# A change to a kernel

A Trainium2 kernel in raw Bass for eight cores. Each change is traced through the code before it is run; then its result is given, and at the end why.

## The inputs

From the reference program:

~~~python
D_MODEL = 2048
BATCH = 8
SEQ = 2048
DEPTH = 1
N_META = 16
D_RNN = D_MODEL
N_RNN_BLOCKS = 8
RNN_BLOCK = D_RNN // N_RNN_BLOCKS
CONV_WIDTH = 4
LRU_C = 8.0
LRU_MIN_RAD = 0.9
LRU_MAX_RAD = 0.999
HEAD_DIM = 64
N_Q_HEADS = D_MODEL // HEAD_DIM
N_KV_HEADS = N_Q_HEADS // 8
GROUP = N_Q_HEADS // N_KV_HEADS
D_ATTN = N_Q_HEADS * HEAD_DIM
D_KV = N_KV_HEADS * HEAD_DIM
WINDOW = 128
BLOCK = 128
ROPE_THETA = 10000.0
NEG_INF = -1e30
N_BRANCHES = 2
LN_EPS = 1e-5
DEEPNORM_ALPHA = (2.0 * DEPTH) ** 0.25
DEEPNORM_BETA = (8.0 * DEPTH) ** -0.25
OFF_GR = D_RNN
OFF_Q = 2 * D_RNN
OFF_K = OFF_Q + D_ATTN
OFF_V = OFF_K + D_KV
OFF_GA = OFF_V + D_KV
OFF_G = OFF_GA + D_ATTN
D_IN = OFF_G + N_BRANCHES * D_MODEL
kernel_name = "hybrid_rglru_swa_sink_gated_merge"
def setup_inputs(seed: int = 0) -> dict:
    key = jax.random.key(seed)
    ks = jax.random.split(key, 24)
    f32 = jnp.float32
    nrm = lambda k, shape, scale: jax.random.normal(k, shape, f32) * scale
    u = jax.random.uniform(ks[12], (DEPTH, D_RNN), f32, LRU_MIN_RAD, LRU_MAX_RAD)
    s_rad = u ** (1.0 / LRU_C)
    lru_lambda = jnp.log(s_rad) - jnp.log1p(-s_rad)
    return {
        "x": jax.random.normal(ks[0], (BATCH, SEQ, D_MODEL), f32),
        "meta_tokens": nrm(ks[1], (N_META, D_MODEL), 1.0),
        "ln_emb_g": 1.0 + nrm(ks[2], (D_MODEL,), 0.01),
        "ln_emb_b": nrm(ks[3], (D_MODEL,), 0.01),
        "w_in": nrm(ks[4], (DEPTH, D_MODEL, D_IN), D_MODEL ** -0.5),
        "b_in": nrm(ks[5], (DEPTH, D_IN), 0.01),
        "conv_w": nrm(ks[6], (DEPTH, CONV_WIDTH, D_RNN), CONV_WIDTH ** -0.5),
        "conv_b": nrm(ks[7], (DEPTH, D_RNN), 0.01),
        "w_ra": nrm(ks[8], (DEPTH, N_RNN_BLOCKS, RNN_BLOCK, RNN_BLOCK), RNN_BLOCK ** -0.5),
        "b_ra": nrm(ks[9], (DEPTH, D_RNN), 0.01),
        "w_ri": nrm(ks[10], (DEPTH, N_RNN_BLOCKS, RNN_BLOCK, RNN_BLOCK), RNN_BLOCK ** -0.5),
        "b_ri": nrm(ks[11], (DEPTH, D_RNN), 0.01),
        "lru_lambda": lru_lambda,
        "sinks": nrm(ks[13], (DEPTH, N_Q_HEADS), 0.5),
        "w_rnn_out": nrm(ks[14], (DEPTH, D_RNN, D_MODEL), D_RNN ** -0.5 * DEEPNORM_BETA),
        "w_attn_out": nrm(ks[15], (DEPTH, D_ATTN, D_MODEL), D_ATTN ** -0.5 * DEEPNORM_BETA),
        "w_o": nrm(ks[16], (DEPTH, D_MODEL, D_MODEL), D_MODEL ** -0.5 * DEEPNORM_BETA),
        "b_o": nrm(ks[17], (DEPTH, D_MODEL), 0.01),
        "ln_g": 1.0 + nrm(ks[18], (DEPTH, D_MODEL), 0.01),
        "ln_b": nrm(ks[19], (DEPTH, D_MODEL), 0.01),
    }
~~~

## The kernel

This version passes the check below. Parts that the changes do not touch are left out, as marked.

~~~python
import contextlib
import numpy as np
import ml_dtypes
import concourse.bass as bass
import concourse.mybir as mybir
from concourse.bass_utils import run_bass_kernel_spmd
F32 = mybir.dt.float32
BF16 = mybir.dt.bfloat16
AF = mybir.ActivationFunctionType
ALU = mybir.AluOpType
D = 2048
SEQ = 2048
NMETA = 16
NT = 1024
OFF_GR, OFF_Q, OFF_K, OFF_V, OFF_GA, OFF_G = 2048, 4096, 6144, 6400, 6656, 8704
D_IN = 12800
LN_EPS = 1e-5
ALPHA = 2.0 ** 0.25
RING = 4
MOVES = 12
KW = 128 + NT
BASE, END = 20608, 229368
TQ, TK, TGA, TGR, TMG = 32, 48, 50, 16, 66
CHUNKS = [((NMETA, 512), (NMETA + 512, 512)), ((0, 512), (512, 512))]
CHUNKS_M = [((0, 348), (348, 346), (694, 346)), ((0, 512), (512, 512))]
OFFS = (NMETA, 0)
class Signal:
    def __init__(self, sem, counts):
        self.sem = sem
        self.counts = counts
        self.n = 0
    def step(self, key, by=1):
        self.n += by
        self.counts[key] = self.n
        return by
    def at(self, key):
        return self.counts[key] if self.counts else 1
class Once:
    def __init__(self, e):
        self.e = e
        self.upto = {}
    def wait_ge(self, signal, key):
        v = signal.at(key)
        if v > self.upto.get(id(signal), 0):
            self.upto[id(signal)] = v
            self.e.wait_ge(signal.sem, v)
class Plan:
    def __init__(self):
        self.steps = []
        self.bank = {}
        self.slot = {}
        self.slot_before = {}
# ... lines 53 to 61 left out
        for ps in range(2):
            self.one(ps)
    def add(self, *step):
        self.steps.append(step)
    def use(self, b):
        self.clock += 1
        self.used[b] = self.clock
    def z(self, key, tile=None):
        b = min(self.zpool, key=lambda i: self.used[i])
        self.use(b)
        self.bank[key] = b
        if tile is not None:
            self.last_group[tile] = key
        self.add("z", key, tile)
    def s(self, key):
        self.sc += 1
        b = 3 + self.sc % 3
        self.use(b)
        self.bank[key] = b
    def w(self, tile, wide=False):
        i = self.wc % RING
        self.wc += 2 if wide else 1
        self.slot[tile] = i
        self.slot_before[tile] = [t for t in self.in_slot[i:i + 1 + wide] if t is not None]
        self.in_slot[i:i + 1 + wide] = [tile] * (1 + wide)
        self.add("w", tile)
    def number(self, what, key):
        n = self.nth.get(what, 0)
        self.nth[what] = n + 1
        self.nth[what, key] = n
    def move(self, key):
        if key[1] == "q":
            self.number("move", key)
        self.add("move", key)
    def rope(self, key, part):
        if part == 0:
            self.number("rope", key)
            early = [k for k in self.ropes if k[0] == key[0]] if key[1] == "k" or key[2] == 0 else None
            self.buf[key] = len(early) % 6 if early is not None else len(self.ropes) % 2
            self.buf_before[key] = ([k for k in self.ropes if self.buf[k] == self.buf[key]] or [None])[-1]
            self.ropes.append(key)
        self.add("rope", key, part)
        if part == 2:
            self.move(key)
    def one(self, ps):
        items = []
        pace = [0.0]
        def item():
            if items:
                items.pop(0)()
        def drain():
            while items:
                item()
        def pump():
            if not items and self.zpool == [0, 1]:
                self.zpool = [0, 1, 2, 6, 7]
            pace[0] += 0.57 if len(items) > 15 else (0.7, 0.72)[ps]
            while pace[0] >= 1.0:
                pace[0] -= 1.0
                item()
        def q_tiles(kh, p):
            for a in range(2):
                self.w((ps, "q", kh, p, a))
        def q_chunk(kh, p, c):
            for a in range(2):
                self.z((ps, "q", kh, p, c, a), (ps, "q", kh, p, a))
                self.rope((ps, "q", kh, p, c), a)
                if a == 1:
                    self.rope((ps, "q", kh, p, c), 2)
                ga_step()
                pump()
        def k_tiles():
            for a in range(2):
                self.w((ps, "k", a))
        def k_group(c, a):
            self.z((ps, "k", c, a), (ps, "k", a))
            self.rope((ps, "k", c), a)
            if a == 1:
                self.rope((ps, "k", c), 2)
        def k_chunk(c):
            for a in range(2):
                k_group(c, a)
        def v_block(b):
            self.z((ps, "v", b), (ps, "v"))
            self.add("v", (ps, "v", b))
        def attend(t):
            self.zpool = [0, 1]
            if t < 32:
                self.add("scores", (ps, t // 8, t % 8))
            if t > 0:
                self.add("weighted", (ps, (t - 1) // 8, (t - 1) % 8))
            if t < 32:
                self.add("mask", (ps, t // 8, t % 8))
            if t > 0:
                self.add("heads", (ps, (t - 1) // 8, (t - 1) % 8))
        waiting = [[], []]
        def ga_step(key=None):
            for k in waiting[1]:
                self.add("silu3", k)
            waiting[1] = waiting[0]
            for k in waiting[0]:
                self.add("silu2", k)
            waiting[0] = []
            if key is not None:
                self.add("silu1", key)
                waiting[0] = [key]
        def ga_tile(j, pieces=[]):
            tile = (ps, "ga", j)
            self.w(tile)
            for c in range(2):
                key = (ps, "ga", j, c)
                self.z(key, tile)
                self.number("ga", key)
                ga_step(key)
                pump()
                for piece in pieces[:2]:
                    conv(*piece)
                del pieces[:2]
        def xr_chunks(ft):
            self.add("halo", (ps, ft))
            tile = (ps, "xr", ft)
            self.w(tile)
            def one(c):
                key = (ps, "xr", ft, c)
                self.z(key, tile)
                self.add("xr", key)
                ga_step()
                pump()
            return [lambda c=c: one(c) for c in range(len(CHUNKS_M[ps]))]
        def xr_tile(ft):
            for f in xr_chunks(ft):
                f()
        def conv(ft, *parts):
            for part in parts or range(5):
                self.add("conv", (ps, ft), part)
# ... lines 197 to 218 left out
        def gr_tile(ft):
            tile = (ps, "gr", ft)
            self.w(tile)
            for c in range(2):
                key = (ps, "gr", ft, c)
                self.z(key, tile)
                self.number("gr", key)
                self.add("gr", key)
        def mg_chunks(which, c):
            tile = (ps, "mg", which, c)
            self.w(tile)
            def one(h):
                self.z((ps, "mg", which, c, h), tile)
                self.add("mg", (ps, "mg", which, c, h))
            return [lambda h=h: one(h) for h in range(2)]
        def y_tile(which, c):
            tile = (ps, "y", which, c)
            self.w(tile)
            for h in range(2):
                key = (ps, "y", which, c, h)
                self.z(key, tile)
                self.add("y", key)
# ... lines 241 to 255 left out
                if 10 <= s <= 17:
                    self.add("emb", s - 10)
                    if s - 8 < 8:
                        self.add("x_again", (ps, "e", s - 8))
            w0 = 20 if ps == 0 else 12
            if w0 <= s < w0 + 8:
                self.add("wo", (ps, (s - w0) // 4, (s - w0) % 4))
        def turn(step):
            if ps == 0 and 13 <= step <= 20:
                self.add("emb_turn", step - 13)
        self.zpool = [0, 1, 2, 6, 7] if ps == 0 else [0, 1, 2, 3, 4, 5, 6, 7]
        if ps == 0:
            self.add("start", 0)
            self.add("stats", 0)
            self.add("root", 0)
            self.add("normal", 0)
            self.add("stats", 1)
            self.add("root", 1)
            self.add("normal", 1)
            self.add("stats", 2)
            for bi in range(9):
                for g in range(3):
                    self.s((ps, "t", bi, g))
                    self.add("turn", (bi, g))
                self.add("leave", (bi, 0))
                if 1 <= bi < 8:
                    self.add("root", bi + 1)
                if bi + 2 < 9:
                    self.add("normal", bi + 2)
                if bi + 3 < 9:
                    self.add("stats", bi + 3)
                self.add("leave", (bi, 1))
                self.add("leave", (bi, 2))
                if bi >= 3:
                    v_block(bi - 3)
                self.s((ps, "t", bi, 3))
                self.add("turn", (bi, 3))
                self.add("leave", (bi, 3))
                if bi == 0:
                    self.add("meta_h", 0)
                if bi == 3:
                    self.z((ps, "vm"), (ps, "v"))
                    self.add("vm", (ps, "vm"))
                if bi == 3:
                    self.add("tables", 0)
                    k_tiles()
                if bi == 6:
                    q_tiles(0, 0)
                if bi >= 7:
                    k_group(0, bi - 7)
            self.zpool = [0, 1, 2, 3, 4, 5, 6, 7]
            v_block(6)
            v_block(7)
            v_block(8)
            k_chunk(1)
            self.add("consts", 0)
            self.add("fixed", 0)
            q_chunk(0, 0, 0)
            k_chunk(2)
            q_chunk(0, 0, 1)
            self.add("values", 0)
            q_tiles(0, 1)
            q_chunk(0, 1, 0)
            q_chunk(0, 1, 1)
            self.add("carry", 0)
        else:
# ... lines 322 to 402 left out
        def out(tb, cg):
            self.z((ps, "o", tb, cg))
            self.add("o", (ps, "o", tb, cg))
# ... lines 406 to 408 left out
        for tb in range(3):
            out(tb, 2)
            out(tb, 3)
            self.add("final", (ps, tb))
            if ps == 0 and tb == 0:
                self.add("h_again", 0)
        for tb in range(3, 8):
# ... lines 416 to 418 left out
def build_program():
    plan = Plan()
    counts = {}
    emit(plan, counts)
    return emit(plan, counts)
def emit(plan, counts):
    nc = bass.Bass("TRN2", target_bir_lowering=False)
    def din(name, shape, dt=F32):
        return nc.dram_tensor(name, list(shape), dt, kind="ExternalInput").ap()
# ... lines 428 to 446 left out
    out_d = nc.dram_tensor("out", [SEQ, D], F32, kind="ExternalOutput").ap()
    r_d = nc.dram_tensor("r_s", [SEQ, D], F32, kind="Internal").ap()
    ht_d = nc.dram_tensor("ht_s", [128, 16, NT], BF16, kind="Internal").ap()
    sbuf = nc.alloc_sbuf_tensor_at("s_all", [128, (END - BASE) // 4], F32, offset=BASE)[:]
    def sb(shape, dt, off):
        n = int(np.prod(shape)) * (2 if dt == BF16 else 4)
        assert BASE <= off and off + n <= END and off % 32 == 0, (off, n)
        w0, cnt = (off - BASE) // 4, int(np.prod(shape))
        v = sbuf[:, w0:w0 + (n + 3) // 4]
# ... lines 456 to 464 left out
    def bump(shape, dt):
        n = int(np.prod(shape)) * (2 if dt == BF16 else 4)
        t = sb(shape, dt, top[0])
        top[0] += (n + 31) // 32 * 32
        return t
    cst = bump([516], F32)
    cstb = bump([704], BF16)
    cln = bump([160], F32)
    identf, ge_c, be_c = cln[:, 0:128], cln[:, 128:144], cln[:, 144:160]
    bin_c, convw, convb = cst[:, 0:100], cst[:, 100:164], cst[:, 164:180]
    hbra, hbri, lam, bv_bc = cst[:, 180:196], cst[:, 196:212], cst[:, 212:228], cst[:, 228:484]
# ... lines 476 to 484 left out
    rs_all = bump([17], F32)
    stats = [bump([4, 6], F32) for i in range(2)]
    sums = [bump([4, 6], F32) for i in range(3)]
    smean = [bump([4], F32) for i in range(2)]
    KTP = bump([4, 128], BF16)
    VtP = bump([2, 4, 64], BF16)
    KM = bump([4, 64], BF16)
    VM = bump([4, 64], BF16)
# ... lines 493 to 502 left out
    FE = F0 + (END - F0) // 32 * 32
    regs = [HT0, OG0]
    HT = [sb([16, NMETA + NT], BF16, HT0), sb([16, NT], BF16, OG0)]
    OG = [sb([16, NT], BF16, OG0), sb([16, NT], BF16, HT0)]
    AT = sb([16, NT], BF16, AT0)
    MX = sb([16, NT], BF16, MX0)
# ... lines 509 to 519 left out
    KT = sb([4, KW], BF16, F0 + 20736)
    Vt = sb([10, 4, 64], BF16, F0 + 29952)
    PT = [[sb([2, 512], BF16, F0 + 35072 + 4096 * i + 2048 * j) for j in range(2)] for i in range(2)]
    lts = [sb([512], F32, F0 + 43264), sb([512], F32, F0 + 18688)]
    KX = sb([4, 8, 192], BF16, AT0)
    MKX = sb([4, 8, 128], BF16, AT0 + 12288)
    VX = [sb([8, 4, 64], BF16, AT0 + 20480 + 4096 * i) for i in range(2)]
    ogt = sb([512], F32, F0 + 16640)
    WX = NMETA + NT
    xr = sb([2, 3 + WX], F32, MX0)
    xc = sb([2, WX], F32, MX0 + 8352)
    xcb = sb([2, WX], BF16, MX0 + 16672)
    s1b = [sb([512], F32, MX0 + 20832 + 2048 * i) for i in range(2)]
    tr = [sb([WX], F32, MX0 + 24928), sb([WX], F32, F0 + 4160)]
    ti = [sb([WX], F32, F0 + 8320 * i) for i in range(2)]
    a2 = sb([2, WX], F32, F0 + 4160 * 3)
    tAB = [sb([NT], F32, FE - 8192), sb([NT], F32, FE - 4096)]
    G2, B2 = sb([D], F32, F0), sb([D], F32, F0 + 8192)
    xj = [sb([D], F32, F0 + 16384 + 8192 * i) for i in range(2)]
    hj = sb([D], BF16, F0 + 32768)
    wo01 = sb([2, 16, 512], BF16, F0)
    wo23 = [sb([2, 16, 512], BF16, regs[i]) for i in range(2)]
    ry = [sb([D], F32, AT0 + 8192 * i) for i in range(3)]
    LG, LB = sb([D], F32, AT0 + 24576), sb([D], F32, FE - 8192)
    psum = nc.alloc_psum_tensor("ps", [128, 4096], F32)[:]
    BK = [psum[:, 512 * i:512 * i + 512] for i in range(8)]
    SM, SX = psum[:, 1024:2048], psum[:, 2048:3072]
    with contextlib.ExitStack() as st:
        def signal(name):
            return Signal(st.enter_context(nc.semaphore(name)), counts.setdefault(name, {}))
        pe_z = signal("pe_dense_done")
        pe_t = signal("pe_turned")
        pe_s = signal("pe_scores_done")
        pe_o = signal("pe_heads_done")
        act_root = signal("act_root")
        act_h = signal("act_h_written")
        act_z = signal("act_dense_read")
        act_p = signal("act_probabilities")
        act_r = signal("act_reciprocal")
        act_silu = signal("act_silu")
        act_gate = signal("act_gate")
        act_decay = signal("act_decay")
        act_const = signal("act_const")
        act_stg = signal("act_stage_full")
        dve_init = signal("dve_init")
        dve_stat = signal("dve_stats")
        dve_norm = signal("dve_normal")
        dve_v = signal("dve_v_written")
        dve_rope = signal("dve_rope")
        dve_mask = signal("dve_masked")
        dve_head = signal("dve_heads_out")
        dve_silu = signal("dve_silu")
        dve_carry = signal("dve_carry")
        dve_conv = signal("dve_conv")
        dve_u = signal("dve_u")
        dve_scan = signal("dve_scan")
        dve_gr = signal("dve_rnn_out")
        dve_y = signal("dve_merged")
        dve_res = signal("dve_residual")
        dve_emb = signal("dve_embedded")
        dve_o = signal("dve_output")
        x_in = [signal(f"x_in{i}") for i in range(4)]
        c_in = {n: signal("in_" + n) for n in ("cln", "sink", "cst", "cstb", "cos0", "sin0", "cos1", "sin1", "wvf", "gain", "bias", "shift")}
        w_in = [signal(f"w_in{i}") for i in range(RING)]
        wg_in = [signal(f"wg_in{i}") for i in range(2)]
# ... lines 585 to 594 left out
        def move_of(key):
            return keys_in[key[0]][key[2]] if key[1] == "k" else moved[plan.nth["move", key] % MOVES]
        def x_block(bi):
            if bi == 0:
                return meta_d, NMETA, 0, 16
            b = bi - 1
            return x_d[b * 128:b * 128 + 128, :], 128, NMETA + b * 128, b
        def wide_v(ps):
            return wv_f if ps == 0 else wv2[plan.slot[1, "v"] // 2]
        def wait_weights(w, tile):
            if tile == (0, "v"):
                w.wait_ge(c_in["wvf"], 0)
            else:
                w.wait_ge(w_in[plan.slot[tile]], tile)
        def k_chunk_of(ps, token):
            return [i for i, (a, n) in enumerate(CHUNKS_M[ps]) if a <= token + OFFS[ps] < a + n][0]
        def move_keys(w, e, key):
            ps = key[0]
            sig, d = move_of(key), ab[plan.buf[key]]
            cs, n = CHUNKS_M[ps][key[2]]
            c1 = 128 + cs - OFFS[ps]
            w.wait_ge(dve_rope, key + (5,))
            if ps == 1:
                w.wait_ge(pe_z, (0, "o", 7, 3))
            for kh in range(4):
                for a in range(2):
                    for half in range(2):
                        r0 = half * 64 + a * 32
                        e.dma_start(out=KT[r0:r0 + 32, kh, c1:c1 + n], in_=d[kh * 32:kh * 32 + 32, a, 0:n]).then_inc(sig.sem, sig.step(key, 16))
        def tensor_program(e):
            w = Once(e)
            freed = {}
            def h_ready(ps, c1, kc):
                if ps == 0:
                    bi = max(0, (c1 - NMETA + 127) // 128)
                    w.wait_ge(act_h, (bi, 3))
                elif kc % 4 == 0:
                    w.wait_ge(h_in[kc // 4], 0)
            def take(b):
                for signal_, key in freed.get(b, ()):
                    w.wait_ge(signal_, key)
            def dense(key, tile):
                ps, kind = key[:2]
                b = plan.bank[key]
                bank = BK[b]
                if kind in ("q", "k", "ga", "xr", "gr", "mg"):
                    c = key[-2] if kind in ("q", "k") else key[-1]
                    cs, n = (CHUNKS_M if kind in ("k", "xr") else CHUNKS)[ps][c]
                    wt = wz[plan.slot[tile]]
                    wait_weights(w, tile)
                    take(b)
                    for kc in range(16):
                        h_ready(ps, cs + n, kc)
                        mm = e.matmul(bank[:, 0:n], lhsT=wt[:, kc, :], rhs=HT[ps][:, kc, cs:cs + n], start=kc == 0, stop=kc == 15)
                    mm.then_inc(pe_z.sem, pe_z.step(key))
                    if kind in ("q", "k"):
                        freed[b] = [(dve_rope, key + ("sin",))]
                    else:
                        freed[b] = [{"ga": (dve_silu, key + (1,)), "gr": (dve_gr, key + (2,))}.get(kind, (act_z, key))]
                elif kind == "y":
                    which, c, h = key[2:]
                    wt, src = wz[plan.slot[tile]], (AT, OG[ps])[which]
                    wait_weights(w, tile)
                    take(b)
                    if which:
                        w.wait_ge(dve_silu, (ps, "ga", 15, 1, 4))
                    else:
                        w.wait_ge(dve_gr, (ps, "gr", 15, 1, 2))
                    for kc in range(16):
                        mm = e.matmul(bank, lhsT=wt[:, kc, :], rhs=src[:, kc, 512 * h:512 * h + 512], start=kc == 0, stop=kc == 15)
                    mm.then_inc(pe_z.sem, pe_z.step(key))
                    freed[b] = [(dve_y, key)]
                elif kind == "v":
                    blk = key[2]
# ... lines 669 to 672 left out
                    take(b)
                    for kc in range(16):
                        h_ready(ps, c1, kc)
                        mm = e.matmul(bank[r0:r0 + t1 - t0, 0:256], lhsT=HT[ps][:, kc, c0:c1], rhs=wide_v(ps)[:, kc, :], start=kc == 0, stop=kc == 15)
                    mm.then_inc(pe_z.sem, pe_z.step(key))
                    freed[b] = [(dve_v, key)]
                elif kind == "vm":
                    wait_weights(w, tile)
                    w.wait_ge(dve_carry, "meta_h")
                    take(b)
                    for kc in range(16):
                        mm = e.matmul(bank[0:80, 0:256], lhsT=hTm[:, kc, :], rhs=wide_v(ps)[:, kc, :], start=kc == 0, stop=kc == 15)
                    mm.then_inc(pe_z.sem, pe_z.step(key))
                    freed[b] = [(dve_v, key)]
                else:
                    tb, cg = key[2:]
                    wo = wo01[:, cg] if cg < 2 else wo23[ps][:, cg - 2]
                    take(b)
                    for kc in range(16):
                        w.wait_ge(dve_y, (ps, "mx", kc, tb // 4))
                        if kc % 4 == 0:
                            w.wait_ge(wo_in[kc // 4], (ps, cg, kc // 4))
                        mm = e.matmul(bank, lhsT=MX[:, kc, tb * 128:tb * 128 + 128], rhs=wo[:, kc, :], start=kc == 0, stop=kc == 15)
                    mm.then_inc(pe_z.sem, pe_z.step(key))
                    freed[b] = [(dve_o, key)]
            for kind, *rest in plan.steps:
                key = rest[0]
                if kind == "z":
                    dense(key, rest[1])
                elif kind == "turn":
                    bi, g = key
                    n = x_block(bi)[1]
                    b = plan.bank[0, "t", bi, g]
                    w.wait_ge(c_in["cln"], 0)
                    w.wait_ge(dve_norm, (bi, 2))
                    take(b)
                    for j in range(4):
                        kc = 4 * g + j
                        mm = e.transpose(out=BK[b][:, j * 128:j * 128 + n], in_=xn[bi % 3][0:n, kc * 128:kc * 128 + 128], identity=identf[0:n, 0:n])
                    mm.then_inc(pe_t.sem, pe_t.step((bi, g)))
                    freed[b] = [(act_h, (bi, g))]
                elif kind == "scores":
                    ps, kh, n = key
                    q, q0 = Qg[kh % 2], n * 128
                    for p in range(2):
                        mk = (ps, "q", kh, p, n // 4)
                        w.wait_ge(move_of(mk), mk)
                    for c in range(len(CHUNKS_M[ps])):
                        w.wait_ge(move_of((ps, "k", c)), (ps, "k", c))
                    w.wait_ge(dve_carry, ("keys", ps))
                    w.wait_ge(act_const, ("meta keys", ps))
                    for half in range(2):
                        r0 = 64 * half
                        take(2 + half)
                        e.matmul(BK[2 + half].rearrange("p (a b) -> p a b", a=4), lhsT=KT[r0:r0 + 64, kh, q0 + 64:q0 + 192], rhs=q[r0:r0 + 64, :, q0:q0 + 128],
                                 start=True, stop=True).then_inc(pe_s.sem, pe_s.step(key + ("m",)))
                        freed[2 + half] = [(act_p, key + (0,))]
                    for j in range(2):
                        for half in range(2):
                            r0 = 64 * half
                            take(4 + half)
                            mm = e.matmul(BK[4 + half].rearrange("p (a b) -> p a b", a=4)[:, :, 64 * j:64 * j + 64],
                                          lhsT=KX[r0:r0 + 64, kh, n, 64 * (1 - j):64 * (1 - j) + 128],
                                          rhs=q[r0:r0 + 64, :, q0 + 64 * j:q0 + 64 * j + 64], start=True, stop=True)
                    mm.then_inc(pe_s.sem, pe_s.step(key + ("x",)))
                    for half in range(2):
                        freed[4 + half] = [(act_p, key + (1,))]
                elif kind == "weighted":
                    ps, kh, n = key
# ... lines 742 to 748 left out
                    for b, den in ((7, 1), (6, 0)):
                        take(b)
                        for half in range(2):
                            e.matmul(BK[b][64 * half:64 * half + 64, :], lhsT=(sum_m0 if alone else sum_m) if den else Vt[:, n + 1, kh, :], rhs=pm[:, half, :],
                                     start=True, stop=False)
                        for j in range(2):
                            for half in range(2):
                                mm = e.matmul(BK[b][64 * half:64 * half + 64, :].rearrange("p (a b) -> p a b", a=4)[:, :, 64 * j:64 * j + 64],
                                              lhsT=(sum_x1 if j else sum_x00 if alone else sum_x0) if den else VX[j][:, n, kh, :],
                                              rhs=px[:, half, :, 64 * j:64 * j + 64], start=False, stop=j == 1)
                        mm.then_inc(pe_o.sem, pe_o.step((ps, kh, n, den)))
                    freed[7] = [(act_r, (ps, kh, n, 0))]
                    freed[6] = [(dve_head, (ps, kh, n, 1))]
                elif kind == "gate":
                    ps, _, ft, gi, c = key
                    nb, f2 = ft // 2, ft % 2
                    cs, n = CHUNKS_M[ps][c]
                    b = plan.bank[key]
                    w.wait_ge(wg_in[nb % 2], (ps, nb))
                    w.wait_ge(dve_conv, (ps, 2 * nb + 1))
                    take(b)
                    for kc in range(2):
                        mm = e.matmul(BK[b][:, 0:n], lhsT=wg[nb % 2][:, gi, kc, f2 * 128:f2 * 128 + 128], rhs=xcb[:, kc, cs:cs + n], start=kc == 0, stop=kc == 1)
                    mm.then_inc(pe_s.sem, pe_s.step(key))
                    freed[b] = [(act_gate, key)]
                elif kind == "emb_turn":
                    w.wait_ge(dve_emb, (key, "h"))
                    for g in range(2):
                        take(6 + g)
                        v = BK[6 + g].bitcast(BF16)
                        for j in range(8):
                            mm = e.transpose(out=v[:, j * 128:j * 128 + 128], in_=hj[:, (8 * g + j) * 128:(8 * g + j + 1) * 128], identity=identb)
                        mm.then_inc(pe_t.sem, pe_t.step(("emb", key, g)))
                        freed[6 + g] = [(act_stg, (key, g))]
        def scalar_program(e):
            w = Once(e)
            loaded = [""]
            def table(name):
                if loaded[0] != name:
                    loaded[0] = name
                    e.preload_act_table_set(name)
            for kind, *rest in plan.steps:
                key = rest[0]
                if kind == "root":
                    n, slot = x_block(key)[1], x_block(key)[3]
                    table("sqrt_and_others")
                    w.wait_ge(dve_init, "eps")
                    w.wait_ge(dve_stat, (key, 4))
                    e.activation(out=rs_all[0:n, slot:slot + 1], in_=mv_all[0:n, slot, 1:2], func=AF.Sqrt, bias=eps_t[0:n, :]).then_inc(act_root.sem, act_root.step(key))
                elif kind == "leave":
                    bi, g = key
                    n, col0 = x_block(bi)[1:3]
                    w.wait_ge(pe_t, (bi, g))
                    for j in range(4):
                        kc = 4 * g + j
                        a = e.activation(out=HT[0][:, kc, col0:col0 + n], in_=BK[plan.bank[0, "t", bi, g]][:, j * 128:j * 128 + n], func=AF.Identity,
                                         scale=ge_c[:, kc:kc + 1], bias=be_c[:, kc:kc + 1])
                    a.then_inc(act_h.sem, act_h.step((bi, g)))
                elif kind == "consts":
                    table("natural_log_exp_and_others")
                    w.wait_ge(c_in["sink"], 0)
                    w.wait_ge(c_in["cst"], 0)
                    e.activation(out=cl[:], in_=lam, func=AF.Exp, scale=-1.0).then_inc(act_const.sem, act_const.step("exp"))
                    w.wait_ge(act_const, "exp")
                    e.activation(out=cl[:], in_=cl[:], func=AF.Ln, bias=one_t[:]).then_inc(act_const.sem, act_const.step("ln"))
                elif kind == "tables" and key == 1:
                    table("natural_log_exp_and_others")
                elif kind == "move" and key[1] == "k" and key not in ((0, "k", 0), (0, "k", 1)):
                    move_keys(w, e, key)
                elif kind == "fixed":
                    if key == 0:
                        w.wait_ge(dve_norm, (8, 2))
                    else:
                        for tb in range(5, 8):
                            w.wait_ge(y_out[tb % 3], (0, tb))
                        w.wait_ge(dve_o, (0, 7, 3))
                    w.wait_ge(c_in["cstb"], 0)
                    e.activation(out=MKX[:].rearrange("p a b c -> p (a b) c"), in_=mask_x.unsqueeze(1).broadcast_to([128, 32, 128]), func=AF.Identity).then_inc(
                        act_const.sem, act_const.step(("masks", key)))
                    w.wait_ge(dve_v, (0, "vm"))
                    vm = VM[:].unsqueeze(1)
# ... lines 830 to 833 left out
                elif kind == "carry":
                    w.wait_ge(dve_carry, "meta keys")
                    e.activation(out=KX[:, :, :, 64:128], in_=KM[:].unsqueeze(2).broadcast_to([128, 4, 8, 64]), func=AF.Identity).then_inc(
                        act_const.sem, act_const.step(("meta keys", key)))
                    w.wait_ge(c_in["sink"], 0)
                    w.wait_ge(act_const, ("masks", key))
                    for j in range(2):
# ... lines 841 to 854 left out
                elif kind == "weighted":
# ... lines 856 to 858 left out
                    if n >= 2 or kh > 0:
                        w.wait_ge(dve_head, (ps, kh, n - 2, 1) if n >= 2 else (ps, kh - 1, n + 6, 1))
                    e.activation(out=lt, in_=BK[7], func=AF.Ln).then_inc(act_r.sem, act_r.step((ps, kh, n, 0)))
                    w.wait_ge(act_r, (ps, kh, n, 0))
                    e.activation(out=lt, in_=lt, func=AF.Exp, scale=-1.0).then_inc(act_r.sem, act_r.step((ps, kh, n, 1)))
# ... lines 864 to 871 left out
                elif kind == "xr":
# ... lines 873 to 877 left out
                    else:
                        w.wait_ge(pe_s, (ps, 2, 7, "x"))
                    e.activation(out=xr[:, ft % 2, 3 + cs:3 + cs + n], in_=BK[plan.bank[key]][:, 0:n], func=AF.Identity, bias=bin_c[:, ft:ft + 1]).then_inc(
                        act_z.sem, act_z.step(key))
                elif kind == "gate":
# ... lines 883 to 894 left out
                    if ft >= 2:
                        w.wait_ge(dve_scan, (ps, ft - 2, 1)) if gi == 0 else w.wait_ge(dve_gr, (ps, "gr", ft - 2, 1, 1))
                    e.activation(out=((tr, ti)[gi][f2])[:, cs:cs + n], in_=BK[plan.bank[key]][:, 0:n], func=AF.Tanh, scale=0.5,
                                 bias=(hbra, hbri)[gi][:, ft:ft + 1]).then_inc(act_gate.sem, act_gate.step(key))
                elif kind == "decay":
# ... lines 900 to 915 left out
                elif kind == "roots":
                    ps, nb = key
                    W = OFFS[ps] + NT
# ... lines 919 to 922 left out
                elif kind == "gr":
# ... lines 924 to 927 left out
                    if i >= 2:
                        w.wait_ge(dve_gr, i - 2)
                    e.activation(out=s1b[i % 2], in_=BK[plan.bank[key]], func=AF.Tanh, scale=0.5, bias=hbin_c[:, TGR + ft:TGR + ft + 1]).then_inc(
                        act_z.sem, act_z.step(key))
                elif kind == "mg":
# ... lines 933 to 938 left out
                    else:
                        w.wait_ge(dve_head, (ps, 3, 7, 1))
                    e.activation(out=tAB[which][:, 512 * h:512 * h + 512], in_=BK[plan.bank[key]], func=AF.Tanh, scale=0.5, bias=hbin_c[:, t:t + 1]).then_inc(
                        act_z.sem, act_z.step(key))
                elif kind == "emb_turn":
                    if key > 0:
                        w.wait_ge(h_out, key - 1)
                    for g in range(2):
                        w.wait_ge(pe_t, ("emb", key, g))
                        e.activation(out=stg[:, 8 * g:8 * g + 8, :], in_=BK[6 + g].bitcast(BF16).rearrange("p (a b) -> p a b", a=8), func=AF.Identity).then_inc(
                            act_stg.sem, act_stg.step((key, g)))
                elif kind == "emb":
# ... lines 951 to 965 left out
        def vector_program(e):
            w = Once(e)
            def block_stats(x, n, st_, mv, sig, key):
                for j in range(4):
                    e.bn_stats(out=st_[0:n, j, :], in_=x[0:n, j * 512:(j + 1) * 512]).then_inc(sig.sem, sig.step((key, j)))
                w.wait_ge(sig, (key, 3))
                e.bn_aggr(out=mv, in_=st_[0:n].rearrange("p a b -> p (a b)")).then_inc(sig.sem, sig.step((key, 4)))
            def v4(a):
                return a.rearrange("p (a b) -> p a b", a=4)
            def normalise(ps, tb, h, nh):
                m, c0, c1 = smean[tb % 2], D * h // nh, D * (h + 1) // nh
                v = ry[tb % 3][:, c0:c1]
                w.wait_ge(dve_o, (ps, tb, "rstd"))
                e.scalar_tensor_tensor(out=v, in0=v, scalar=m[:, 0:1], in1=LG[:, c0:c1], op0=ALU.subtract, op1=ALU.mult).then_inc(
                    dve_o.sem, dve_o.step((ps, tb, h, "c")))
                w.wait_ge(dve_o, (ps, tb, h, "c"))
                e.scalar_tensor_tensor(out=v, in0=v, scalar=m[:, 3:4], in1=LB[:, c0:c1], op0=ALU.mult, op1=ALU.add).then_inc(
                    dve_o.sem, dve_o.step((ps, tb, h)))
            for kind, *rest in plan.steps:
                key = rest[0]
                if kind == "start":
                    e.memset(eps_t[:], LN_EPS)
                    e.memset(one_t[:], 1.0).then_inc(dve_init.sem, dve_init.step("eps"))
                    for t in (halo, hlast, VM, KM, hTm):
                        e.memset(t[:], 0.0).then_inc(dve_init.sem, dve_init.step("init"))
                elif kind == "stats":
                    _, n, _, slot = x_block(key)
                    w.wait_ge(x_in[key % 4], key)
                    if key >= 2:
                        w.wait_ge(dve_stat, (key - 2, 4))
                    block_stats(xb[key % 4], n, stats[key % 2], mv_all[0:n, slot, :], dve_stat, key)
                elif kind == "normal":
                    _, n, _, slot = x_block(key)
                    r = rs_all[0:n, slot:slot + 1]
                    w.wait_ge(act_root, key)
                    e.reciprocal(out=r, in_=r).then_inc(dve_norm.sem, dve_norm.step((key, 1)))
                    if key >= 3:
                        w.wait_ge(pe_t, (key - 3, 3))
                    w.wait_ge(dve_stat, (key, 4))
                    w.wait_ge(dve_norm, (key, 1))
                    e.tensor_scalar(out=xn[key % 3][0:n, :], in0=xb[key % 4][0:n, :], scalar1=mv_all[0:n, slot, 0:1], scalar2=r,
                                    op0=ALU.subtract, op1=ALU.mult).then_inc(dve_norm.sem, dve_norm.step((key, 2)))
                elif kind == "meta_h":
                    w.wait_ge(act_h, (0, 3))
                    w.wait_ge(dve_init, "init")
                    e.tensor_copy(out=hTm[:, :, 0:16], in_=HT[0][:, :, 0:16])
                    e.tensor_copy(out=hTm[:, :, 64:80], in_=HT[0][:, :, 0:16]).then_inc(dve_carry.sem, dve_carry.step("meta_h"))
                elif kind == "v":
                    ps, _, b = key
                    w.wait_ge(pe_z, key)
                    w.wait_ge(c_in["cst"], 0)
                    r0, r1 = 64 if b == 0 else 0, 64 if b == 8 else 128
                    e.tensor_tensor(out=Vt[r0:r1, b + 1, :, :], in0=v4(BK[plan.bank[key]][r0:r1, 0:256]), in1=v4(bv_bc[r0:r1]), op=ALU.add).then_inc(dve_v.sem, dve_v.step(key))
                elif kind == "vm":
                    w.wait_ge(pe_z, key)
                    w.wait_ge(c_in["cst"], 0)
                    w.wait_ge(dve_init, "init")
                    for half in range(2):
                        r0 = half * 64
                        e.tensor_tensor(out=VM[r0:r0 + 16, :, :], in0=v4(BK[plan.bank[key]][r0:r0 + 16, 0:256]), in1=v4(bv_bc[r0:r0 + 16]),
                                        op=ALU.add).then_inc(dve_v.sem, dve_v.step(key))
                elif kind == "rope":
                    ps, c, part = key[0], key[-1], rest[1]
                    cs, n = (CHUNKS_M if key[1] == "k" else CHUNKS)[ps][c]
                    t = TK if key[1] == "k" else TQ + 4 * key[2] + 2 * key[3]
                    i = plan.nth["rope", key]
                    t1, t2, t3, t4 = [r[:, 0:n] for r in rt]
                    cos, sin = cosT[:, cs:cs + n], sinT[:, cs:cs + n]
                    if part < 2:
                        z, bias = BK[plan.bank[key + (part,)]][:, 0:n], bin_c[:, t + part:t + part + 1]
                        if part == 0:
                            w.wait_ge(c_in["cst"], 0)
                            w.wait_ge(c_in["cos" + str(ps)], 0)
                            w.wait_ge(c_in["sin" + str(ps)], 0)
                            if i >= 1:
                                w.wait_ge(dve_rope, i - 1)
# ... lines 1042 to 1107 left out
                elif kind == "heads":
# ... lines 1109 to 1113 left out
                    if kh in (0, 3):
                        e.tensor_tensor(out=dst, in0=v4(BK[6]), in1=v4(lt), op=ALU.mult).then_inc(dve_head.sem, dve_head.step(key + (1,)))
                    else:
                        if n > 0 or kh > 1:
                            w.wait_ge(dve_head, (ps, kh, n - 1, 2) if n > 0 else (ps, kh - 1, 7, 2))
                        e.tensor_tensor(out=ogt, in0=BK[6], in1=lt, op=ALU.mult).then_inc(dve_head.sem, dve_head.step(key + (1,)))
                        w.wait_ge(dve_head, key + (1,))
                        w.wait_ge(dve_silu, (ps, "ga", 4 * kh + 3, n // 4, 3))
                        e.tensor_tensor(out=dst, in0=v4(ogt), in1=dst, op=ALU.mult).then_inc(dve_head.sem, dve_head.step(key + (2,)))
                elif kind == "silu1":
# ... lines 1124 to 1126 left out
                    if nth >= 2:
                        w.wait_ge(dve_silu, nth - 2)
                    e.tensor_scalar(out=gz[i], in0=BK[plan.bank[key]], scalar1=bin_c[:, TGA + j:TGA + j + 1], scalar2=-80.0, op0=ALU.add, op1=ALU.max).then_inc(
                        dve_silu.sem, dve_silu.step(key + (1,)))
                elif kind == "silu3":
# ... lines 1132 to 1203 left out
                elif kind == "gr":
                    ps, _, ft, c = key
                    cs, n = CHUNKS[ps][c]
                    i = plan.nth["gr", key]
                    s, zb = s1b[i % 2], BK[plan.bank[key]]
                    w.wait_ge(act_z, key)
                    w.wait_ge(dve_scan, (ps, ft, 1))
# ... lines 1211 to 1219 left out
                elif kind == "y":
# ... lines 1221 to 1223 left out
                    w.wait_ge(pe_z, key)
                    e.scalar_tensor_tensor(out=d, in0=d, scalar=1.0, in1=BK[plan.bank[key]], op0=ALU.add, op1=ALU.mult).then_inc(dve_y.sem, dve_y.step(key))
                    if which == 0:
                        w.wait_ge(dve_y, key)
# ... lines 1228 to 1234 left out
                elif kind == "res_consts":
                    w.wait_ge(c_in["gain"], ("r", key))
                    e.tensor_scalar(out=G2[:], in0=G2[:], scalar1=ALPHA, scalar2=None, op0=ALU.mult).then_inc(dve_res.sem, dve_res.step((key, "g")))
                    w.wait_ge(c_in["bias"], ("r", key))
                    w.wait_ge(c_in["shift"], key)
                    e.scalar_tensor_tensor(out=B2[:], in0=B2[:], scalar=ALPHA, in1=xj[0][:], op0=ALU.mult, op1=ALU.add).then_inc(dve_res.sem, dve_res.step((key, "b")))
                elif kind == "res":
# ... lines 1242 to 1248 left out
                elif kind == "emb":
# ... lines 1250 to 1253 left out
                    if key >= 2:
                        w.wait_ge(dve_emb, (key - 2, 4))
                    block_stats(x, 128, stats[key % 2], mv_all[:, slot, :], dve_emb, key)
                    w.wait_ge(act_root, ("emb", key))
                    e.reciprocal(out=rs, in_=rs).then_inc(dve_emb.sem, dve_emb.step((key, "r")))
                    w.wait_ge(dve_emb, (key, "r"))
                    w.wait_ge(c_in["gain"], ("e", 0))
                    e.scalar_tensor_tensor(out=x[:], in0=x[:], scalar=mv_all[:, slot, 0:1], in1=G2[:], op0=ALU.subtract, op1=ALU.mult).then_inc(dve_emb.sem, dve_emb.step((key, "c")))
                    w.wait_ge(dve_emb, (key, "c"))
                    w.wait_ge(c_in["bias"], ("e", 0))
                    if key > 0:
                        w.wait_ge(pe_t, ("emb", key - 1, 1))
                    e.scalar_tensor_tensor(out=hj[:], in0=x[:], scalar=rs, in1=B2[:], op0=ALU.mult, op1=ALU.add).then_inc(dve_emb.sem, dve_emb.step((key, "h")))
                elif kind == "o":
# ... lines 1268 to 1272 left out
                    w.wait_ge(pe_z, key)
                    e.scalar_tensor_tensor(out=y, in0=BK[plan.bank[key]], scalar=0.5, in1=y, op0=ALU.mult, op1=ALU.add).then_inc(dve_o.sem, dve_o.step(key))
                    w.wait_ge(dve_o, key)
                    e.bn_stats(out=sums[tb % 3][:, cg, :], in_=y).then_inc(dve_o.sem, dve_o.step((ps, tb, cg, "s")))
                elif kind == "final":
# ... lines 1278 to 1284 left out
                    e.reciprocal(out=m[:, 3:4], in_=m[:, 3:4]).then_inc(dve_o.sem, dve_o.step((ps, tb, "rstd")))
                    w.wait_ge(c_in["gain"], ("o", ps))
                    w.wait_ge(c_in["bias"], ("o", ps))
                    if (ps, tb) != (0, 7):
                        nh = 4 if (ps, tb) == (1, 7) else 1
# ... lines 1290 to 1293 left out
        def gpsimd_program(e):
            w = Once(e)
            for kind, *rest in plan.steps:
                key = rest[0]
                if kind == "start":
                    w.wait_ge(x_in[1], 1)
                    e.dma_start(out=wv_f[:], in_=w_v_d).then_inc(c_in["wvf"].sem, c_in["wvf"].step(0, 16))
                    w.wait_ge(x_in[6 % 4], 6)
                elif kind == "w":
# ... lines 1303 to 1309 left out
                    else:
# ... lines 1311 to 1313 left out
                        e.dma_start(out=wz[i][:], in_=src).then_inc(w_in[i].sem, w_in[i].step(key, 16))
                elif kind == "tables" and key == 1:
                    w.wait_ge(pe_z, (0, "o", 7, 3))
                    e.dma_start(out=cosT[:, 0:NT], in_=cos_d[:, NMETA + NT:NMETA + 2 * NT]).then_inc(c_in["cos1"].sem, c_in["cos1"].step(0, 16))
                    e.dma_start(out=sinT[:, 0:NT], in_=sin_d[:, NMETA + NT:NMETA + 2 * NT]).then_inc(c_in["sin1"].sem, c_in["sin1"].step(0, 16))
                elif kind == "wg":
                    ps, nb = key
# ... lines 1321 to 1342 left out
        def sync_program(e):
            w = Once(e)
            def load_x(bi):
                src, n = x_block(bi)[:2]
                e.dma_start(out=xb[bi % 4][0:n, :], in_=src).then_inc(x_in[bi % 4].sem, x_in[bi % 4].step(bi, 16))
            def load(name, key, dst, src):
                e.dma_start(out=dst, in_=src).then_inc(c_in[name].sem, c_in[name].step(key, 16))
            for kind, *rest in plan.steps:
                key = rest[0]
                if kind == "start":
                    load_x(0)
                    load("cln", 0, cln, cln_d)
                    load_x(1)
                    for j in range(2):
# ... lines 1357 to 1437 left out
                elif kind == "h_again":
                    w.wait_ge(h_out, 7)
                    w.wait_ge(pe_z, (0, "y", 1, 15, 1))
                    for q in range(4):
                        e.dma_start(out=HT[1][:, 4 * q:4 * q + 4, :], in_=ht_d[:, 4 * q:4 * q + 4, :]).then_inc(h_in[q].sem, h_in[q].step(0, 16))
                elif kind == "stored" or kind == "final" and key != (0, 7):
                    ps, tb = key
# ... lines 1445 to 1466 left out
        def _(e):
            tensor_program(e)
        @block.scalar
        def _(e):
            scalar_program(e)
        @block.vector
        def _(e):
            vector_program(e)
        @block.gpsimd
        def _(e):
            gpsimd_program(e)
        @block.sync
        def _(e):
            sync_program(e)
    return nc
def _host_layout(inp):
# ... lines 1483 to 1530 left out
    common = {
# ... lines 1532 to 1545 left out
        "cos_t": np.ascontiguousarray(np.tile(np.cos(ang).astype(f), (4, 1))),
        "sin_t": np.ascontiguousarray(np.tile(np.sin(ang).astype(f), (4, 1))),
# ... lines 1548 to 1556 left out
def kernel(**inputs):
    nc = build_program()
    maps = _host_layout(inputs)
    res = run_bass_kernel_spmd(nc, maps, core_ids=list(range(8)))
    out = np.stack([np.asarray(r["out"], dtype=np.float32) for r in res.results], axis=0)
    return out
~~~

## The check

Each version is built for the chip and then run in the instruction-level simulator with its race detector on. The run must end, and the outputs must be finite and agree with the reference within bounds. A version can fail by a data race, a semaphore race, a deadlock, NaN or inf, wrong values, a read of memory that it has not written, or a refusal by the build. The simulator fills memory that was never written with NaN and refuses most reads of bytes that still belong to an earlier tile. The race detector takes semaphore waits and drains, with what follows from them, as order. Queue order serves between TensorE's matmuls and transposes, except in the row-tile case below; on another engine it does not order a compute instruction's write after an earlier compute instruction's read, whatever the distance. It also counts as data races, when nothing orders them, two engines on one PSUM bank and 32-partition quadrant, reads included; two matmuls from different row tiles of one tiling mode into one bank and quadrant; and two Pool instructions in which different Q7 cores both read or both write the same 16 partitions, the cores being counted from each operand's start partition. A wait on an engine's compute instruction covers its earlier compute instructions. Most reads of SBUF or PSUM bytes last written under another tensor's name are refused, padding included.

## Change 1, to the kernel above

~~~diff
--- before.py
+++ after.py
@@ -280,10 +280,6 @@
                 self.add("leave", (bi, 0))
                 if 1 <= bi < 8:
                     self.add("root", bi + 1)
-                if bi + 2 < 9:
-                    self.add("normal", bi + 2)
-                if bi + 3 < 9:
-                    self.add("stats", bi + 3)
                 self.add("leave", (bi, 1))
                 self.add("leave", (bi, 2))
                 if bi >= 3:
@@ -291,6 +287,10 @@
                 self.s((ps, "t", bi, 3))
                 self.add("turn", (bi, 3))
                 self.add("leave", (bi, 3))
+                if bi + 2 < 9:
+                    self.add("normal", bi + 2)
+                if bi + 3 < 9:
+                    self.add("stats", bi + 3)
                 if bi == 0:
                     self.add("meta_h", 0)
                 if bi == 3:
@@ -553,6 +553,7 @@
         pe_o = signal("pe_heads_done")
         act_root = signal("act_root")
         act_h = signal("act_h_written")
+        dve_h = signal("dve_h_written")
         act_z = signal("act_dense_read")
         act_p = signal("act_probabilities")
         act_r = signal("act_reciprocal")
@@ -628,6 +629,7 @@
                 if ps == 0:
                     bi = max(0, (c1 - NMETA + 127) // 128)
                     w.wait_ge(act_h, (bi, 3))
+                    w.wait_ge(dve_h, bi)
                 elif kc % 4 == 0:
                     w.wait_ge(h_in[kc // 4], 0)
             def take(b):
@@ -710,7 +712,7 @@
                         kc = 4 * g + j
                         mm = e.transpose(out=BK[b][:, j * 128:j * 128 + n], in_=xn[bi % 3][0:n, kc * 128:kc * 128 + 128], identity=identf[0:n, 0:n])
                     mm.then_inc(pe_t.sem, pe_t.step((bi, g)))
-                    freed[b] = [(act_h, (bi, g))]
+                    freed[b] = [(act_h, (bi, g))] + ([(dve_h, bi)] if g == 3 else [])
                 elif kind == "scores":
                     ps, kh, n = key
                     q, q0 = Qg[kh % 2], n * 128
@@ -799,7 +801,7 @@
                     bi, g = key
                     n, col0 = x_block(bi)[1:3]
                     w.wait_ge(pe_t, (bi, g))
-                    for j in range(4):
+                    for j in range(2 if g == 3 else 4):
                         kc = 4 * g + j
                         a = e.activation(out=HT[0][:, kc, col0:col0 + n], in_=BK[plan.bank[0, "t", bi, g]][:, j * 128:j * 128 + n], func=AF.Identity,
                                          scale=ge_c[:, kc:kc + 1], bias=be_c[:, kc:kc + 1])
@@ -1005,8 +1007,19 @@
                     w.wait_ge(dve_norm, (key, 1))
                     e.tensor_scalar(out=xn[key % 3][0:n, :], in0=xb[key % 4][0:n, :], scalar1=mv_all[0:n, slot, 0:1], scalar2=r,
                                     op0=ALU.subtract, op1=ALU.mult).then_inc(dve_norm.sem, dve_norm.step((key, 2)))
+                elif kind == "leave" and key[1] == 3:
+                    bi, g = key
+                    n, col0 = x_block(bi)[1:3]
+                    w.wait_ge(c_in["cln"], 0)
+                    w.wait_ge(pe_t, (bi, g))
+                    for j in (2, 3):
+                        kc = 4 * g + j
+                        a = e.tensor_scalar(out=HT[0][:, kc, col0:col0 + n], in0=BK[plan.bank[0, "t", bi, g]][:, j * 128:j * 128 + n], scalar1=ge_c[:, kc:kc + 1],
+                                            scalar2=be_c[:, kc:kc + 1], op0=ALU.mult, op1=ALU.add)
+                    a.then_inc(dve_h.sem, dve_h.step(bi))
                 elif kind == "meta_h":
                     w.wait_ge(act_h, (0, 3))
+                    w.wait_ge(dve_h, 0)
                     w.wait_ge(dve_init, "init")
                     e.tensor_copy(out=hTm[:, :, 0:16], in_=HT[0][:, :, 0:16])
                     e.tensor_copy(out=hTm[:, :, 64:80], in_=HT[0][:, :, 0:16]).then_inc(dve_carry.sem, dve_carry.step("meta_h"))
~~~

### Trace

1. The diff, hunk by hunk.
   - Plan, `one(0)`: `normal(bi+2)` and `stats(bi+3)` move from after `leave (bi,0)` to after `leave (bi,3)`, ahead of `meta_h`. This changes the VectorE order.
   - Signals: a new `dve_h` semaphore.
   - `h_ready`: adds a wait on `dve_h` for `bi` beside `act_h (bi,3)`.
   - `turn`: `freed[b]` for g == 3 also lists `(dve_h, bi)`. Banks 3 to 5.
   - ScalarE `leave`: g == 3 handles j = 0, 1 only, so kc 12 and 13 and bank columns 0 to 255.
   - VectorE `leave` for g == 3: j = 2, 3, so kc 14 and 15 and bank columns 256 to 511. It writes `HT[0]` and increments `dve_h`.
   - `meta_h`: a new wait on `dve_h` for 0.

2. Moved steps: can the new order deadlock? At bi = 0, VectorE now runs `leave (0,3)`, `normal(2)`, `stats(3)`, `meta_h`.
   - `leave (0,3)` waits `pe_t (0,3)`. TensorE gets there with `dve_norm (0,2)`, which was produced before the loop.
   - `normal(2)` waits `act_root` for 2. ScalarE emits that root in trip bi = 1, after `leave (1,0)`, which waits `pe_t (1,0)`.
   - Turn (1,0) needs `dve_norm (1,2)`, which also comes before the loop, and a bank.
   - `b = 3 + self.sc % 3` cycles three banks, so the fifth turn reuses the bank of the second, (0,1), freed by `act_h (0,1)`.
   - Root 2 waits `dve_stat (2,4)`, and `stats(2)` stands before the loop.
   This trip completes.

3. A middle trip, bi = 3. `normal(5)` waits root 5, which ScalarE reaches in trip 4 after `leave (4,0)`. Turn (4,0) needs `dve_norm (4,2)`, made by VectorE in trip 2. Its bank was last used three turns earlier, by (3,1), and was freed by `act_h`. A bank that carried g == 3 of trip 3 is reused first by turn (4,2), which then waits `dve_h` for 3. That increment precedes `normal(5)` on VectorE. `normal(5)` also waits `pe_t (2,3)`, long done. No cycle is visible.

4. Last trips. For bi = 7 only root 8 is added, since `bi + 2 < 9` fails. `normal(8)` belongs to trip 6 and waits root 8, reached after `leave (7,0)`. Turn (7,0) needs `normal(7)` from trip 5. `k_group(0, 0)` in trip 7 covers columns 0 to 348, so `h_ready` computes (348 - 16 + 127) // 128 = 3 and waits `dve_h` for 3, already past. The `v_block` column lines are partly left out in `dense`, and so are the `load_x` waits in `sync_program`; nothing is claimed from them.

5. `HT[0]` coverage: does any reader miss the VectorE half? Dense groups with ps == 0 pass through `h_ready`, which now waits both `act_h (bi,3)` and `dve_h`. A wait on a later `bi` covers the earlier ones because both counters rise in queue order. `meta_h` copies all 16 kc of columns 0 to 15, and its own engine wrote kc 14 and 15. The Trainium skill's VectorE page says the drain does not make a same-engine read-after-write safe, but the added `w.wait_ge(dve_h, 0)` supplies the semaphore. That closes the read side.

6. Semaphore values. `dve_h.step(bi)` raises the counter once per block, giving 1 to 9 in order on one engine. `a.then_inc` is on the j = 3 instruction, and a wait on an engine's compute instruction covers its earlier compute instructions, so j = 2 is covered. Only VectorE increments it, leaving no semaphore race here.

7. Operand legality. The new `tensor_scalar` takes one PSUM tensor input in fp32, two fp32 `[128,1]` pointer scalars from `cln`, and a bf16 SBUF output. VectorE may read PSUM, and the two scalars share a dtype. For bi = 0, `out` and `in0` have 16 partitions and the scalars span 128, the same slice form that the ScalarE `activation` uses with `scale=ge_c[:, kc:kc + 1]`. The printed lines show no refusal. `w.wait_ge(c_in["cln"], 0)` orders the read of the constants after their load.

8. Bank reuse: can TensorE overwrite while VectorE still reads? `freed[b] = [(act_h, (bi, g))] + ([(dve_h, bi)] if g == 3 else [])` and `take(b)` make TensorE wait for both readers. Write-after-read against TensorE is therefore ordered.

9. The two readers against each other: what orders ScalarE's half with VectorE's half of one bank? Both read `BK[plan.bank[0, "t", bi, 3]]`, which is one 2 KiB bank. ScalarE reads columns 0 to 127 and 128 to 255; VectorE reads 256 to 383 and 384 to 511. The partitions are 0 to n-1 on both sides, so quadrant 0 for bi = 0 and all four quadrants for n = 128.
   - ScalarE's only wait there is `w.wait_ge(pe_t, (bi, g))`.
   - VectorE's waits are `c_in["cln"]` and the same `pe_t (bi, 3)`.
   - VectorE does not wait `act_h (bi,3)` before its reads; the first such wait, in `meta_h`, comes after them.
   - ScalarE does not wait `dve_h` anywhere in its printed branches.

10. Indirect order, bi = 0. Before `leave (0,3)`, VectorE has run `start`, `stats` 0 to 2 and `normal` 0 and 1. The ScalarE events these wait for are roots 0 and 1, which are earlier than `leave (0,3)`. Before its own `leave (0,3)`, ScalarE has waited for `dve_stat` of 0 and 1 and for `pe_t` events, all earlier than VectorE's new reads. TensorE's `take` comes only after both readers. Neither side precedes the other.

11. Indirect order, middle trip. At bi = 3 VectorE has waited root 4 through `normal(4)` in trip 2, which follows ScalarE's `leave (3,0)` and not `leave (3,3)`. The reads again start from the shared `pe_t (3,3)` increment. Disjoint columns do not help: the Trainium skill's PSUM page states that ScalarE and VectorE on one bank × quadrant collide, read against read included, even at disjoint columns. The check counts reads in the same way.

12. Weighing. Deadlock, semaphore values, coverage of `HT[0]`, operand rules and bank reuse by TensorE hold in the printed lines. The unordered pair in steps 9 to 11 exists for every block from bi = 0 on, released by one semaphore value, and no line separates the two engines. It would be met at the first `leave (0,3)`, before any output exists. The forecast is a data race reported as a PSUM bank conflict between ScalarE and VectorE reads of the g == 3 turn bank.

Verdict before the run: it fails with a data race (chance of passing: 4 in 100).

### Result

The version failed with a data race.

~~~text
PsumBankConflict: PSUM bank conflict (core 0): DVE READ(ps) and the earlier Activation READ(ps) both use PSUM bank 4, partitions 0-31, and nothing orders them: the earlier instruction is Activation instruction #16 and engine DVE is only synchronized with Activation instructions through #6.
Prior Instruction I-13278 : ACT Activation out=[dt.bfloat16@s_all_43_set+28256:[[104380, 128], [1, 16]]] in=[dt.float32@ps_set+2176:[[4096, 128], [1, 16]], dt.float32@s_all_43_set+1029:[[52190, 128], [1, 1]], dt.float32@s_all_43_set+1013:[[52190, 128], [1, 1]], 0] func=ActivationFunctionType.Identity  update:S[act_h_written]++1
Current Instruction I-15920 : DVE TensorScalarPtr out=[dt.bfloat16@s_all_43_set+29296:[[104380, 128], [1, 16]]] in=[dt.float32@ps_set+2304:[[4096, 128], [1, 16]], dt.float32@s_all_43_set+1014:[[52190, 128], [1, 1]], dt.float32@s_all_43_set+1030:[[52190, 128], [1, 1]]] op0=AluOpType.mult reverse0=False op1=AluOpType.add reverse1=False apply_transpose=False is_tensor_scalar_addr=False is_scalar_tensor_tensor=False is_tensor_tensor_scan=False negate_second_output=False 
~~~

## Trying a fix

Steps 9 and 10 found it. Activation #16 is the j = 1 read in `leave (0,3)` (2176), the DVE read its j = 2 (2304), both bank 4; #6 ends `leave (0,0)`. The repair must order them: VectorE waits `act_h (bi,3)`, keeping the split.

~~~diff
--- before.py
+++ after.py
@@ -1013,4 +1013,5 @@
                     w.wait_ge(c_in["cln"], 0)
                     w.wait_ge(pe_t, (bi, g))
+                    w.wait_ge(act_h, (bi, 3))
                     for j in (2, 3):
                         kc = 4 * g + j
~~~

`act_h (bi,3)` rises on ScalarE's last read of the bank, so VectorE's two reads follow, and `take(b)` already waits for both readers. ScalarE reaches that increment needing only `pe_t` and root `bi + 1`, whose `stats` VectorE issued earlier, so the printed lines show no cycle. The main risk is a fault in the moved `normal` and `stats` steps, or in left-out waits on `act_h`, that the conflict hid. Chance of passing: 91 in 100.

The patched version passed the check.

The run confirms that the added wait cures the fault and that no second one shows in the simulator; the patched version was not run on a chip. VectorE keeps its half, but the two copies no longer overlap; `w.wait_ge(pe_t, (bi, g))` beside it is now implied. The forecast's "needing only `pe_t` and root `bi + 1`" fits trips 1 to 7; trips 0 and 8 add no such root.

## Why change 1 failed

The check's rule decides: two engines on one PSUM bank and quadrant need an order, reads included. The Trainium skill's PSUM page agrees. Before the change only ScalarE read the turned data in these banks.

A run on a chip can go wrong too (not tried): the page measures ScalarE-read against VectorE-read raising `PSUM_COLLISION` with wrong data when the streams overlap.

The trace in hindsight. The forecast was right, by the true cause: step 9 decided it, with step 10 ruling out an indirect order.

False words:
- Step 9, "The partitions are 0 to n-1 on both sides, so quadrant 0 for bi = 0": the turned data puts n on the columns, so all 128 partitions and four quadrants are read; the message prints `[4096, 128], [1, 16]`. The column ranges of steps 1 and 9 hold for n = 128 only: for block 0 each j reads 16 columns, which start at 128 * j.
- Step 7, "For bi = 0, `out` and `in0` have 16 partitions": they have 128 partitions and 16 columns.
- Step 5, "Dense groups with ps == 0 pass through `h_ready`": the `y`, `vm` and `o` kinds do not call it.

Step 10 omits the order through `pe_t` from `leave (0,0)`. The patched version's pass settles the deadlock and operand doubts of steps 2 to 4 and 7 for the simulator.

To carry over. When a change has ScalarE and VectorE evacuate the same quadrant of one PSUM bank, check that semaphore waits, direct or through other engines, put one engine's reads before the other's: disjoint columns and a shared wait on TensorE do not order them.
